# A change to a kernel

A Trainium2 kernel in Tile. Each change is traced through the code before it is run; then its result is given, and at the end why.

## The inputs

From the reference program:

~~~python
D_MODEL = 1024
BATCH = 1
SEQ = 2048
DEPTH = 1
CTX_LEN = 256
GRID_W = 64
ATT_HEADS = 8
ATT_KV_HEADS = 2
ATT_GROUP = ATT_HEADS // ATT_KV_HEADS
ATT_HEAD_DIM = 64
ATT_WIDTH = ATT_HEADS * ATT_HEAD_DIM
ATT_KV_WIDTH = ATT_KV_HEADS * ATT_HEAD_DIM
AXIS_DIM = ATT_HEAD_DIM // 2
ROPE_THETA = 10000.0
Q_BLOCK = 128
HG_HEADS = 4
HG_HEAD_DIM = 128
HG_WIDTH = HG_HEADS * HG_HEAD_DIM
MIX_WIDTH = ATT_WIDTH + HG_WIDTH
CHUNK = 64
D_FF = ((8 * D_MODEL // 3 + 255) // 256) * 256
EPS = 1e-6
IN_SIZES = (ATT_WIDTH, ATT_KV_WIDTH, ATT_KV_WIDTH, HG_WIDTH, HG_WIDTH, HG_WIDTH, HG_WIDTH, HG_WIDTH)
IN_COLS = sum(IN_SIZES)
IN_SPLIT_IDX = tuple(int(v) for v in np.cumsum(IN_SIZES)[:-1])
kernel_name = "hymba_gqa_hgrn2_prefix_dit_block"
_drawn_inputs = setup_inputs
def setup_inputs(seed: int = 0) -> dict:
    key = jax.random.key(seed)
    ks = jax.random.split(key, 17)
    nrm = lambda k, shape, s: jax.random.normal(k, shape, jnp.float32) * s
    return {
        "x": nrm(ks[0], (BATCH, SEQ, D_MODEL), 1.0),
        "c": nrm(ks[1], (BATCH, D_MODEL), 1.0),
        "ctx": nrm(ks[2], (BATCH, CTX_LEN, D_MODEL), 1.0),
        "c_ctx": nrm(ks[3], (D_MODEL,), 1.0),
        "w_mod": nrm(ks[4], (DEPTH, D_MODEL, 6 * D_MODEL), 0.5 * D_MODEL ** -0.5),
        "b_mod": nrm(ks[5], (DEPTH, 6 * D_MODEL), 0.02),
        "g_norm1": 1.0 + nrm(ks[6], (DEPTH, D_MODEL), 0.02),
        "w_in": nrm(ks[7], (DEPTH, D_MODEL, IN_COLS), D_MODEL ** -0.5),
        "g_q": 1.0 + nrm(ks[8], (DEPTH, ATT_HEAD_DIM), 0.02),
        "g_k": 1.0 + nrm(ks[9], (DEPTH, ATT_HEAD_DIM), 0.02),
        "lb_raw": nrm(ks[10], (DEPTH + 1, 2, HG_WIDTH), 0.5),
        "g_hg": 1.0 + nrm(ks[11], (DEPTH, HG_HEAD_DIM), 0.02),
        "w_out": nrm(ks[12], (DEPTH, MIX_WIDTH, D_MODEL), MIX_WIDTH ** -0.5),
        "g_norm2": 1.0 + nrm(ks[13], (DEPTH, D_MODEL), 0.02),
        "w_gu": nrm(ks[14], (DEPTH, D_MODEL, 2 * D_FF), D_MODEL ** -0.5),
        "w_down": nrm(ks[15], (DEPTH, D_FF, D_MODEL), D_FF ** -0.5),
        "g_final": 1.0 + nrm(ks[16], (D_MODEL,), 0.02),
    }
def setup_inputs(seed=0):
    import zlib
    import numpy as np
    out = dict(_drawn_inputs(seed))
    spreads = {}
    factors = {'ctx': 8.0,
     'c_ctx': 7.014,
     'g_norm1': 8.0,
     'g_q': 8.0,
     'g_k': 8.0,
     'lb_raw': 8.0,
     'g_hg': 8.0,
     'g_norm2': 8.0,
     'g_final': 2.861}
    for name, (base, spread) in spreads.items():
        noise = np.random.default_rng([zlib.crc32(name.encode()), seed]).standard_normal(out[name].shape)
        drawn = base * np.exp(spread * noise) if base else spread * noise
        out[name] = __import__('jax').numpy.asarray(drawn.astype(out[name].dtype))
    for name, factor in factors.items():
        out[name] = (out[name] * factor).astype(out[name].dtype)
    return out
~~~

## The kernel

This version passes the check below. Parts that the changes do not touch are left out, as marked.

~~~python
from contextlib import ExitStack
import numpy as np
import concourse.bass as bass
import concourse.tile as tile
from concourse import mybir
from concourse._compat import with_exitstack
F32 = mybir.dt.float32
F32R = mybir.dt.float32r
I32 = mybir.dt.int32
AF = mybir.ActivationFunctionType
ALU = mybir.AluOpType
AX = mybir.AxisListType
P = 128
D = 1024
KT = D // P
T = 2048
NC_TOK = 256
NTOK = T + NC_TOK
# ... lines 19 to 22 left out
NCH = T // P
QSCALE = 128 ** -0.5
ASCALE = 64 ** -0.5
QE = 2
# ... lines 27 to 53 left out
def block_kernel(ctx: ExitStack, tc: tile.TileContext, a: dict, out: bass.AP, dbg=None):
    nc = tc.nc
    PSUM = bass.MemoryType.PSUM
    f32v = lambda t: t.bitcast(F32)
    def pool(stack, name, bufs=1, space=None, side=None):
        kw = dict(name=name, bufs=bufs, reuse_waits="tile", side=side)
        if space is not None:
            kw["space"] = space
        return stack.enter_context(tc.tile_pool(**kw))
    def dram(name, shape):
        return tc.dram_tile(list(shape), F32, name=name)
    modrow = dram("s_mod", [2, 6 * D])
    s_hq = [dram(f"s_hq{h}", [P, T]) for h in range(NH)]
    s_f = [dram(f"s_f{h}", [P, NTOK * 2]) for h in range(NH)]
    s_i = [dram(f"s_i{j}", [NTOK, 256]) for j in range(2)]
    s_g = [dram(f"s_g{j}", [T, 256]) for j in range(2)]
    s_qraw = dram("s_qraw", [2, T, 256])
    s_kraw = dram("s_kraw", [NTOK, P])
# ... lines 72 to 78 stand in the diff
    NHF = NFF // 2
    s_hid = [{n: dram(f"s_hid{j}{n}", [NHF, P, 512]) for n in LEFT} for j in range(2)]
    s_wt = {n: dram(f"s_w{n}", [NHF, P, 512]) for n in RIGHT}
    cst = pool(ctx, "cst")
    identr = cst.tile([P, P], F32R, name="identr")
    ident = f32v(identr)
    with ExitStack() as st:
        ident0 = pool(st, "id0").tile([P, P], F32, name="ident0")
        nc.sync.dma_start(ident0, a["k_ident"])
        nc.vector.tensor_copy(identr, ident0)
    mhalf = cst.tile([P, 8], F32, name="mhalf")
    nc.gpsimd.memset(mhalf, -0.5)
    modc = cst.tile([P, 6, KT], F32, name="modc")
    gcol = cst.tile([P, 2, KT], F32, name="gcol")
    lbc = cst.tile([P, 2, 8], F32, name="lbc")
    def rstd_from(sp, ss, n, width, name, eng=None):
        ms = sp.tile([P, width], F32, tag="ms", name=f"ms_{name}")
        (eng or nc.vector).tensor_scalar(ms, ss, 1.0 / n, EPS, op0=ALU.mult, op1=ALU.add)
# ... lines 97 to 99 left out
    ones = cst.tile([P, 1], F32, name="ones")
    nc.gpsimd.memset(ones, 1.0)
# ... lines 102 to 104 left out
    def columns(sp, ps, name, srcs, dst, tag="rw"):
        n = sum(v.shape[0] for v in srcs)
        rw = sp.tile([P, 512], F32, tag=tag, name=f"rw_{name}", **({"bufs": QE} if tag == "qe" else {}))[:32, :P]
        o = 0
        for v in srcs:
            nc.sync.dma_start(rw[o:o + v.shape[0]], v)
            o += v.shape[0]
        pt = ps.tile([P, 512], F32, tag="t", name=f"pt_{name}")
        nc.tensor.transpose(pt[:, :n], rw[:n], ident[:n, :n])
        nc.vector.tensor_copy(dst, pt[:, :n])
    with ExitStack() as st:
        wmp = pool(st, "wmp", 8)
        sm = pool(st, "sm0", 2)
        ps_m = pool(st, "ps_m", 1, PSUM)
        ps_t = pool(st, "ps_t0", 2, PSUM)
        cc = sm.tile([P, KT, 2], F32, name="cc", bufs=1)
# ... lines 121 to 124 left out
        bcol = sm.tile([P, 2 * KT], F32, name="bcol", bufs=1)
        columns(sm, ps_t, "b", [a["b_mod"][0, :2 * D].rearrange("(k p) -> k p", p=P)], bcol)
        for j in range(8):
            wm = wmp.tile([P, KT, 256], F32, tag="wm", name=f"wm{j}")
            nc.sync.dma_start(wm, w_mod_r[:, :, j * 256:(j + 1) * 256])
            if j in DVE_MOD:
                for r in range(2):
                    acc = sm.tile([P, 256], F32, tag="acc", name=f"acc{j}{r}")
                    nc.vector.tensor_scalar(acc, wm[:, 0, :], sc[:, 0, r:r + 1], None, op0=ALU.mult)
                    for k in range(1, KT):
                        nc.vector.scalar_tensor_tensor(acc, wm[:, k, :], sc[:, k, r:r + 1], acc,
                                                       op0=ALU.mult, op1=ALU.add)
                    for i in range(2):
                        nc.tensor.matmul(pcol[:, 2 * j + i, r:r + 1], acc[:, i * P:(i + 1) * P], ones,
# ... lines 139 to 144 left out
            bm = sm.tile([2, 256], F32, tag="bm2", name=f"bm2{j}")
            nc.vector.tensor_copy(bm, pm[:2, :256])
            for i in range(2):
                nc.tensor.transpose(pcol[:, 2 * j + i, :], bm[:, i * P:(i + 1) * P], ident[:2, :2])
        columns(sm, ps_t, "g", [a["g_norm1"][0].rearrange("(k p) -> k p", p=P),
                                a["g_norm2"][0].rearrange("(k p) -> k p", p=P)],
                gcol.rearrange("p a k -> p (a k)"))
        for r in range(2):
            for which in range(2):
                ks = slice(which * KT, (which + 1) * KT)
                nc.vector.tensor_tensor(modc[:, 2 * r + 1 - which, :], pcol[:, ks, r], bcol[:, ks],
                                        op=ALU.add)
        for v in (0, 2):
            nc.vector.scalar_tensor_tensor(modc[:, v, :], modc[:, v, :], 1.0, gcol[:, 0, :],
                                           op0=ALU.add, op1=ALU.mult)
        lr = sm.tile([P, 2, 8], F32, name="lr", bufs=1)
        columns(sm, ps_t, "lb", [a["lb_raw"][l].rearrange("d (h p) -> (d h) p", p=P) for l in range(2)],
                lr.rearrange("p a k -> p (a k)"))
        lm = sm.tile([P, 8], F32, name="lm", bufs=1)
        nc.vector.tensor_tensor(lm, lr[:, 0, :], lr[:, 1, :], op=ALU.max)
        for l in range(2):
            nc.vector.tensor_tensor(lr[:, l, :], lr[:, l, :], lm, op=ALU.subtract)
        nc.scalar.activation(lr, lr, AF.Exp)
        nc.vector.tensor_tensor(lm, lr[:, 0, :], lr[:, 1, :], op=ALU.add)
        nc.vector.reciprocal(lm, lm)
        for l in range(2):
            nc.vector.tensor_tensor(lbc[:, l, :], lr[:, l, :], lm, op=ALU.mult)
    with ExitStack() as st:
        wst_p = pool(st, "wst", 1, side="right")
        w_pools = [pool(st, "wA", 1), pool(st, "wB", 1, side="right")]
        hTp = pool(st, "hT")
        ev = pool(st, "ev", NEV)
        sm = pool(st, "sm", 4)
# ... lines 178 to 182 left out
        xpp = pool(xp, "xp", 4, side="right")
        xp2 = pool(xp, "xp2", 1, side="right")
        ps_mm = pool(st, "ps_mm", 4, PSUM)
        nchunk = [0]
        def load_w(pieces):
# ... lines 188 to 198 left out
            nc.scalar.activation(wh, ws, AF.Copy)
            if i < 2:
                for q in range(4):
                    ks = slice(2 * q, 2 * q + 2)
                    (nc.vector if q % 2 else nc.gpsimd).tensor_tensor(
                        wl[:, ks, :], ws[:, ks, :], f32v(wh[:, ks, :]), op=ALU.subtract)
            else:
                nc.gpsimd.tensor_tensor(wl, ws, f32v(wh), op=ALU.subtract)
            return wh, wl
        first = []
        with ExitStack() as p1:
            ps_x = pool(p1, "ps_x", 4, PSUM)
            xh = pool(p1, "xh", 2)
            for gr in list(range(1, NTOK // 256)) + [0]:
                if gr == 0:
                    xp.close()
                    hTc = pool(st, "hTc", side="right")
                    hT[0] = [hTc.tile([P, KT, 256], F32R, name=f"hT{w}0") for w in "hl"]
                    xp2 = pool(p1, "xp3", 2, side="right")
                src = a["ctx"][0] if gr == 0 else a["x"][0, (gr - 1) * 256:gr * 256]
# ... lines 219 to 221 left out
                for j in range(2):
                    xt = (xpp if gr else xp2).tile([P, D], F32, tag="xt", name=f"xt{gr}_{j}")
                    nc.sync.dma_start(xt, src[j * P:(j + 1) * P, :])
# ... lines 225 to 228 left out
                    ss = sm.tile([P, 1], F32, tag="ss", name=f"ss{gr}_{j}")
                    nc.scalar.activation(jk, xt, AF.Square, accum_out=ss)
                    rs = rstd_from(sm, ss, D, 1, f"x{gr}_{j}")
                    nc.vector.tensor_scalar(xt, xt, rs, None, op0=ALU.mult)
# ... lines 233 to 238 left out
                for kk in range(KT // 2):
                    pt = ps_x.tile([P, 512], F32, tag="t", name=f"xT{gr}_{kk}")
                    for i in range(2):
                        for j, xt in enumerate(xs):
                            k = 2 * kk + i
                            nc.tensor.transpose(pt[:, i * 256 + j * P:i * 256 + (j + 1) * P],
                                                xt[:, k * P:(k + 1) * P], ident)
                    hh = xh.tile([P, 512], F32, tag="h", name=f"h{gr}_{kk}")
                    for i in range(2):
                        k = 2 * kk + i
                        cs = slice(i * 256, (i + 1) * 256)
                        if kk == 1:
                            nc.scalar.activation(hh[:, cs], pt[:, cs], AF.Identity,
# ... lines 252 to 326 left out
        def tiles_of(ctx_too):
            t = 0
            for b, n in enumerate(sizes):
# ... lines 330 to 333 left out
        def jobs_i(c, w):
            for b, j, t in tiles_of(True):
# ... lines 336 to 338 left out
                nc.scalar.activation(e[:, :256], pm[:, :256], AF.Copy)
                nc.sync.dma_start(s_i[c][t * P:(t + 1) * P, :], e[:, :256])
                yield
        def jobs_g(c, w):
            for b, j, t in tiles_of(False):
# ... lines 344 to 348 left out
                nc.vector.tensor_tensor(e3, e3, ghg[:, None, :].to_broadcast([P, 2, P]), op=ALU.mult)
                nc.sync.dma_start(s_g[c][(t - 2) * P:(t - 1) * P, :], e[:, :256])
                yield
        def jobs_q(c, w):
            for b, j, t in tiles_of(False):
# ... lines 354 to 356 left out
                nc.scalar.activation(e[:, :256], pm[:, :256], AF.Copy)
                nc.sync.dma_start(s_qraw[c, (t - 2) * P:(t - 1) * P, :], e[:, :256])
                yield
        def jobs_kv(_, w):
            tiles = list(tiles_of(True))
            for b, j, t in tiles[2:] + tiles[:2]:
# ... lines 363 to 365 left out
                nc.scalar.activation(e, pm[:, :256], AF.Copy)
# ... lines 367 to 369 left out
        def qk_side(t, c):
# ... lines 371 to 377 left out
            src = s_qraw[c, lt * P:(lt + 1) * P, :] if isq else s_kraw[t * P:(t + 1) * P, :]
            nc.sync.dma_start(raw, src)
            if lt is not None:
                cs = sm.tile([P, 2, 64], F32, tag="cs", name=f"cs{name}", bufs=2)
# ... lines 382 to 385 left out
            ss = sm.tile([P, 4], F32, tag="ss4", name=f"ss{name}")
            nc.vector.tensor_reduce(ss[:, :nh], hv(e[:, :n]), axis=AX.X, op=ALU.add)
            rs = rstd_from(sm, ss[:, :nh], 64, nh, f"q{name}")
            yield
            x = hv(e[:, :n])
            nc.vector.tensor_tensor(x, hv(raw), rs[:, :, None].to_broadcast([P, nh, 64]), op=ALU.mult)
            nc.vector.tensor_tensor(x, x, gqk[:, 0 if isq else 1, None, :].to_broadcast([P, nh, 64]),
                                    op=ALU.mult)
            if lt is not None:
# ... lines 395 to 398 left out
                for g in range(2):
                    for s in range(2):
                        nc.vector.tensor_tensor(
                            y5[:, :, g, s, :], x5[:, :, g, 1 - s, :],
                            sn[:, g, s, :][:, None, :].to_broadcast([P, nh, 16]), op=ALU.mult)
                yield
                nc.gpsimd.tensor_tensor(x, x, cs[:, 0, None, :].to_broadcast([P, nh, 64]), op=ALU.mult)
                nc.vector.tensor_tensor(x, x, y, op=ALU.add)
            yield
            if isq:
                sk = qp.tile([P, 512], F32R, tag="sk", name=f"s{name}", bufs=SK)
                nc.scalar.activation(sk[:, n:], e[:, :n], AF.Copy)
                nc.vector.tensor_tensor(sk[:, :n], e[:, :n], f32v(sk[:, n:]), op=ALU.subtract)
                for _ in range(LAG):
                    yield
                pt = ps_q.tile([P, 512], F32R, tag="pq", name=f"p{name}")
                for i in range(4):
                    half, pr = i // 2, i % 2
                    o = (1 - half) * n + pr * P
                    nc.tensor.transpose(pt[:, i * P:(i + 1) * P], sk[:, o:o + P], identr)
                nc.scalar.activation(sk, f32v(pt), AF.Copy)
                for hh in range(2):
                    nc.sync.dma_start(s_q[c][lt, :, :, hh, :].rearrange("a d x -> d a x"),
                                      f32v(sk[hh * 64:(hh + 1) * 64, :]).rearrange("d (a x) -> d a x", a=2))
                yield
            else:
                sf = qp.tile([P, 512], F32R, tag="sk", name=f"s{name}", bufs=SK)
                sk = sf[:, :256].rearrange("p (g s d) -> p g s d", g=2, s=2)
                nc.scalar.activation(sk[:, :, 0, :], x, AF.Copy)
                nc.vector.tensor_tensor(sk[:, :, 1, :], x, f32v(sk[:, :, 0, :]), op=ALU.subtract)
                for _ in range(LAG):
                    yield
                pt = ps_q.tile([P, 512], F32R, tag="pq", name=f"p{name}")
                for g in range(2):
                    nc.tensor.transpose(pt[:, g * P:(g + 1) * P], sk[:, g].rearrange("p a d -> p (a d)"),
                                        identr)
                nc.scalar.activation(sf[:, :256], f32v(pt[:, :256]), AF.Copy)
                for g in range(2):
                    nc.sync.dma_start(s_k[g][:, t * P:(t + 1) * P], f32v(sf[:, g * P:(g + 1) * P]))
                yield
        side = []
# ... lines 440 to 442 left out
        def pump(n):
            if mqueue and next(mqueue[0], 0) == 0:
                mqueue.pop(0)
            since[0] += 1
            if side and len(active) < n and since[0] >= SP:
                active.append(side.pop(0))
# ... lines 449 to 469 left out
        side += [qk_side(t, None) for t in range(NTOK // P)]
        order = ExitStack()
        order.enter_context(tc.manual_schedule(engines={mybir.EngineType.PE}))
        for i in range(2, len(steps)):
            f, c, _ = steps[i]
            wn = None
            if i in (3, 4):
                side += [qk_side(t + 2, c0) for t in range(NCH) for c0 in (i - 3,)]
# ... lines 478 to 480 left out
            if i == len(steps) - 2:
# ... lines 482 to 484 left out
                nc.vector.scalar_tensor_tensor(modc[:, 4, :], modc[:, 4, :], 1.0, gcol[:, 1, :],
                                               op0=ALU.add, op1=ALU.mult)
            for n, _ in enumerate(f(c, w)):
                if n == 1 and i + 1 < len(steps):
                    wn = load_w(steps[i + 1][2])
                if n >= 2:
                    pump(PUMP)
                    if f in (jobs_hq, jobs_f):
                        pump(PUMP)
            w = wn
        while side or active or mqueue:
            pump(PUMP)
        order.close()
    with ExitStack() as st:
# ... lines 499 to 505 stand in the diff
        hst = ExitStack()
        ps_mx = pool(hst, "ps_mx", 1, PSUM)
        ps_h = pool(hst, "ps_h", 2, PSUM)
        hc = pool(hst, "hc")
        up = pool(hst, "up", 1)
        hp = pool(hst, "hp", 1)
        kp = pool(hst, "kp", 6)
        smh = pool(hst, "smh", 4)
        mask = hc.tile([P, 7, P], I32, name="mask")
        for lv in range(7):
            mf = up.tile([P, P], F32, tag="kt", name=f"mf{lv}", bufs=3)
            nc.sync.dma_start(mf, a["k_mask"][:, lv, :])
            nc.vector.tensor_copy(mask[:, lv, :], mf)
        class Unit:
# ... lines 520 to 534 left out
            def prepare(self):
                h, u, n, F = self.h, self.u, self.n, self.F
                M = up.tile([P, 512], F32, tag="M", name=f"M{h}{u}_0", bufs=4)
                C = up.tile([P, 512], F32, tag="C", name=f"C{h}{u}_0", bufs=4)
# ... lines 539 to 543 left out
                self.M, self.C, self.T = M, C, F
                if u:
                    self.A = kp.tile([P, 512], F32, tag="A", name=f"A{h}{u}", bufs=6)
                    self.Q = kp.tile([P, 2, 512], F32, tag="Q", name=f"Q{h}{u}", bufs=6)
                    self.kk = up.tile([P, 512], F32, tag="o", name=f"kk{h}{u}", bufs=2)
                    nc.gpsimd.tensor_tensor(self.kk, M, C, op=ALU.add)
                    for d in range(2):
                        getattr(nc, QI).tensor_tensor(self.Q[:, 1 - d, :], self.q, F[:, :, d], op=ALU.mult)
            def diagonal(self):
                pa = ps_h.tile([P, 512], F32, tag="h", name=f"pd{self.h}{self.u}")
                for c in range(self.nch):
                    cs = slice(c * P, (c + 1) * P)
                    nc.tensor.matmul(pa[:, cs], self.kk[:, cs], self.q[:, cs], start=True, stop=True)
                nc.scalar.activation(self.A, pa, AF.Copy)
# ... lines 558 to 568 left out
            def level(self, pa=None):
                h, u, n, lv, M, C, Tt = self.h, self.u, self.n, self.lv, self.M, self.C, self.T
                hs = 1 << lv
                nb = n // hs
                if u:
                    nc.vector.copy_predicated(
                        self.A.rearrange("p (c i t) -> p c i t", i=2, t=64),
                        mask[:, lv].rearrange("p (i t) -> p i t", t=64)[:, None].to_broadcast([P, 4, 2, 64]),
                        pa.rearrange("p (c t) -> p c t", t=64)[:, :, None, :].to_broadcast([P, 4, 2, 64]))
# ... lines 578 to 581 left out
                if nb >= 4:
                    nc.gpsimd.tensor_tensor(strided(M2[:], 0, odim), strided(M[:], 0, odim),
                                            strided(Tt[:], 2, [[8, g4], [3, 2], [0, hs]]), op=ALU.mult)
                    idim = [[4 * hs, g4], [hs, 2], [1, hs]]
                    nc.gpsimd.tensor_tensor(strided(C2[:], hs, idim), strided(M[:], hs, idim),
                                            strided(Tt[:], 1, [[8, g4], [5, 2], [0, hs]]), op=ALU.mult)
                    cdim = [[4 * hs, g4], [1, 2 * hs]]
                    nc.scalar.activation(strided(M2[:], hs, cdim), strided(C[:], hs, cdim), AF.Copy)
                    nc.scalar.activation(strided(C2[:], 0, odim), strided(C[:], 0, odim), AF.Copy)
                if u:
# ... lines 592 to 594 left out
                    nc.gpsimd.tensor_tensor(Q4[:, 1, :, 1, :], Q4[:, 1, :, 1, :],
                                            T3[:, :, 0, 0][:, :, None].to_broadcast(sh), op=ALU.mult)
                    nc.gpsimd.tensor_tensor(Q4[:, 0, :, 0, :], Q4[:, 0, :, 0, :],
                                            T3[:, :, 1, 1][:, :, None].to_broadcast(sh), op=ALU.mult)
                T2 = up.tile([P, nb // 2, 2], F32, tag=f"T{lv}", name=f"T{h}{u}_{lv}",
                             bufs=8 if lv == 6 else 2)
                nc.vector.tensor_reduce(T2, Tt[:, :nb, :].rearrange("p (j s) d -> p j d s", s=2),
                                        axis=AX.X, op=ALU.mult)
                self.M, self.C, self.T = M2, C2, T2
                self.lv += 1
            def keys(self, d):
                h, u = self.h, self.u
                pk = ps_h.tile([P, 512], F32, tag="h", name=f"pk{h}{u}{d}")
                for c in range(self.nch):
                    src = (self.M, self.C)[(c + d) % 2]
                    nc.tensor.transpose(pk[:, c * P:(c + 1) * P], src[:, c * P:(c + 1) * P], ident)
                kt = kp.tile([P, 512], F32, tag="kb", name=f"kb{h}{u}", bufs=5) if d else \
                    up.tile([P, 512], F32, tag="kt", name=f"kt{h}{u}", bufs=3)
                nc.scalar.activation(kt[:, :self.n], pk[:, :self.n], AF.Copy)
                self.kt[d] = kt
            def forward(self, V, S):
                ps = ps_h.tile([P, 512], F32, tag="h", name=f"psf{self.h}{self.u}")
                for c in range(self.nch):
                    nc.tensor.matmul(ps[:, c * P:(c + 1) * P], self.kt[0][:, c * P:(c + 1) * P],
                                     V[:, self.t0 // P + c, :], start=True, stop=True)
                for c in range(self.nch):
                    g = self.t0 // P + c
                    if g == 0:
                        nc.vector.tensor_copy(S[:, 1, :], ps[:, :P])
                    else:
                        nc.vector.scalar_tensor_tensor(S[:, g + 1, :], S[:, g, :], self.T[:, c, 0:1],
                                                       ps[:, c * P:(c + 1) * P], op0=ALU.mult, op1=ALU.add)
            def backward(self, V):
                ps = ps_h.tile([P, 512], F32, tag="h", name=f"psb{self.h}{self.u}")
                for c in range(self.nch):
                    nc.tensor.matmul(ps[:, c * P:(c + 1) * P], self.kt[1][:, c * P:(c + 1) * P],
                                     V[:, self.t0 // P + c, :], start=True, stop=True)
                return ps.rearrange("p (c v) -> p c v", v=P)
        class Readout:
# ... lines 634 to 636 left out
            def context(self):
                ps = self.ctx.backward(self.V)
                c = smh.tile([P, P], F32, tag="Sc", name=f"Sc{self.h}", bufs=2)
                nc.scalar.activation(c, ps[:, 0, :], AF.Copy)
                self.state(15, ps[:, 1, :], self.ctx.T[:, 0, 1:2], c)
            def state(self, g, x, coef, add):
                t = self.states[g] = smh.tile([P, P], F32, tag="Sb", name=f"Sb{self.h}_{g}", bufs=8)
                nc.vector.scalar_tensor_tensor(t, x, coef, add, op0=ALU.mult, op1=ALU.add)
            def chain(self, u):
                ps = self.units[u].backward(self.V)
                for c in range(3, -1, -1):
                    g = (u - 1) * 4 + c
                    if g:
                        self.state(g - 1, self.states[g], self.units[u].T[:, c, 1:2], ps[:, c, :])
            def output(self, u):
                h, A, Q = self.h, self.units[u].A, self.units[u].Q
                po = self.po = ps_h.tile([P, 512], F32, tag="h", name=f"po{h}{u}")
                for c in range(3, -1, -1):
                    g = (u - 1) * 4 + c
                    cs = slice(c * P, (c + 1) * P)
                    nc.tensor.matmul(po[:, cs], A[:, cs], self.V[:, g + 2, :], start=True, stop=False)
                    nc.tensor.matmul(po[:, cs], Q[:, 1, cs], self.S[:, g + 2, :], start=False, stop=False)
                    nc.tensor.matmul(po[:, cs], Q[:, 0, cs], self.states.pop(g), start=False, stop=True)
                o = self.o = up.tile([P, 512], F32, tag="o", name=f"o{h}{u}", bufs=2)
                nc.scalar.activation(o, po, AF.Square)
                ss = smh.tile([P, 4], F32, tag="ss4", name=f"sso{h}{u}")
                nc.vector.tensor_reduce(ss, o.rearrange("p (c v) -> p c v", v=P), axis=AX.X, op=ALU.add)
                self.rs = rstd_from(smh, ss, P / QSCALE ** 2, 4, f"o{h}{u}", nc.gpsimd)
                nc.gpsimd.tensor_scalar(self.rs, self.rs, QSCALE, None, op0=ALU.mult)
# ... lines 666 to 668 left out
            def store(self, u):
                o3 = self.o.rearrange("p (c v) -> p c v", v=P)
                nc.vector.tensor_tensor(o3, self.po.rearrange("p (c v) -> p c v", v=P),
                                        self.rs[:, :, None].to_broadcast([P, 4, P]), op=ALU.mult)
                nc.gpsimd.tensor_tensor(o3, o3, self.gt, op=ALU.mult)
                nc.sync.dma_start(s_hg[self.h][(u - 1) * 512:u * 512].rearrange("(c p) v -> p c v", p=P), o3)
        class Recurrence:
            def __init__(self):
# ... lines 677 to 681 left out
                for n in range(4 * NH):
# ... lines 683 to 690 left out
                    elif n % 4 < 3:
# ... lines 692 to 747 left out
            def step(self, r, j):
# ... lines 749 to 751 left out
                if (r, j) in self.plan:
                    f, args = self.plan.pop((r, j))
# ... lines 754 to 764 left out
                pa = ps_h.tile([P, 512], F32, tag="h", name=f"pa{live[0][1].h}{live[0][1].u}{live[0][1].lv}")
                for i, u in live:
                    u.scores(pa[:, i * 256:(i + 1) * 256])
                yield
                for i, u in live:
                    u.level(pa[:, i * 256:(i + 1) * 256])
                    if u.lv == 7:
                        del self.lanes[i]
                yield
        NKT = NTOK // P
        BATCH = 6
        LAGT = 3
        class Item:
# ... lines 778 to 784 stand in the diff
                for dup in range(2):
                    nc.sync.dma_start(f32v(self.qa[dup * 64:(dup + 1) * 64, :]),
# ... lines 787 to 810 stand in the diff
                pm = ps_h.tile([P, 512], F32, tag="h", name=f"pn{self.nm}")
                nc.tensor.transpose(pm[:4, :P], self.neg, ident)
# ... lines 813 to 819 stand in the diff
                if k % 2 == 0:
                    self.pairs[p] = pp.tile([P, 1024], F32, tag="p", name=f"p{self.nm}_{p}")
                s = ps_st.tile([P, 512], F32, tag="s", name=f"s{nm}")
                ks = slice(k * P, (k + 1) * P)
                nc.tensor.matmul(s, KS[self.g][:, ks], self.qa, start=True, stop=False)
# ... lines 825 to 888 stand in the diff
        events = {}
        def at(tick, f, *args):
            events.setdefault(tick, []).append((f, args))
        for n, it in enumerate(items):
            if n:
                at(NKT * (n - 1) - 6, it.load)
                at(NKT * (n - 1) + 4, it.load_low)
                for c, x in enumerate(CHUNKS):
                    at(NKT * (n - 1) + x, it.chunk, c)
                at(NKT * (n - 1) + 14, it.maxima)
        rec = Recurrence()
        STEPS = {0: 0, 1: 1, 3: 2, 4: 3, 6: 4, 7: 5}
        border = ExitStack()
        border.enter_context(tc.manual_schedule(engines={mybir.EngineType.PE}))
# ... lines 903 to 909 stand in the diff
            items[0].chunk(c)
        items[0].maxima()
        for x in sorted(x for x in events if x < 0):
            for f, args in events.pop(x):
                f(*args)
        for x in range(NKT * NIT + 1):
            n, k = divmod(x, NKT)
            item = items[n] if n < NIT else None
            if x % 9 == 0:
                rec.begin(x // 9)
            if item is None:
                assert not rec.lanes and not rec.plan and rec.late is None
                items[-1].products(NKT - BATCH)
# ... lines 923 to 930 left out
                mp = pool(p5, "mp", 2)
                wsp = pool(p5, "wsp", 3)
                ps_y = pool(p5, "ps_y", 2, PSUM)
                ps_mt = pool(p5, "ps_mt", 2, PSUM)
                for k in range(KT):
                    ws = wsp.tile([P, D], F32, tag="ws", name=f"wos{k}")
                    nc.sync.dma_start(ws, a["w_out"][0, k * P:(k + 1) * P, :])
                    nc.scalar.activation(wo[k][0], ws, AF.Copy)
                    (nc.vector if k in WOV else nc.gpsimd).tensor_tensor(
                        wo[k][1], ws, f32v(wo[k][0]), op=ALU.subtract)
                nc.sync.dma_start(gate1, rows_bcast(modrow[0, 2 * D:3 * D]))
                mixed = {}
                def mix_token(t):
# ... lines 944 to 968 stand in the diff
                rec.step(x // 9, j)
                if j != 5:
                    next(rec.beside, 0)
            for f, args in events.pop(x, ()):
                f(*args)
            made = iter(())
            if x % 9 == 8:
                made = rec.round()
                next(made, 0)
            if x % BATCH == LAGT - 1 and x >= BATCH:
# ... lines 979 to 985 stand in the diff
        vA = pool(st, "vA", 8 * KT // 2, side="right")
        tmp = pool(st, "tmp", 10, side="right")
        ps0 = pool(st, "ps0", 4, PSUM, "right")
        t512 = lambda n: tmp.tile([P, 512], F32, tag="x", name=n)
        KH = KT // 2
        raw, V = {}, {}
        serial = [0]
        def slot(pl, dt=F32R):
            serial[0] += 1
            return pl.tile([P, 512], dt, tag="x", name=f"x{serial[0]}")
        def parts(name, src, eng, ph, pl):
            hi, lo = slot(ph), slot(pl)
            nc.scalar.activation(hi, src, AF.Copy)
            eng.tensor_tensor(lo, src, f32v(hi), op=ALU.subtract)
# ... lines 1000 to 1002 left out
        def project_token(t):
            rw = slice(t * P, (t + 1) * P)
            mh, ml = mixed.pop(t)
            xn = [t512(f"xn{t}{hf}") for hf in range(2)]
            x1 = mp.tile([P, D], F32, tag="x1", name=f"x1_{t}")
            ss = sm.tile([P, 2], F32, tag="ss2", name=f"ss2_{t}")
            for hf in range(2):
                cs = slice(hf * 512, (hf + 1) * 512)
                nc.sync.dma_start(xn[hf], a["x"][0, rw, cs])
            for hf in range(2):
                cs = slice(hf * 512, (hf + 1) * 512)
                py = ps_y.tile([P, 512], F32, tag="y", name=f"y{t}_{hf}")
                for k in range(KT):
                    for i, (m, w) in enumerate(((mh, wo[k][0]), (mh, wo[k][1]), (ml, wo[k][0]))):
                        nc.tensor.matmul(py, m[:, k, :], w[:, cs],
                                         start=(k == 0 and i == 0), stop=(k == KT - 1 and i == 2))
                nc.vector.tensor_tensor(x1[:, cs], py, gate1[:, cs], op=ALU.mult)
                nc.vector.tensor_tensor(x1[:, cs], x1[:, cs], xn[hf], op=ALU.add)
                nc.scalar.activation(xn[hf], x1[:, cs], AF.Square, accum_out=ss[:, hf:hf + 1])
                if hf == 0 and (t + 1) % NCH != NCH // 2:
                    mix_token((t + 1) % NCH)
            nc.sync.dma_start(s_x1[rw, :], x1)
            s1 = sm.tile([P, 1], F32, tag="ss", name=f"ss1_{t}")
            nc.vector.tensor_tensor(s1, ss[:, 0:1], ss[:, 1:2], op=ALU.add)
            rs = rstd_from(sm, s1, D, 1, f"x2_{t}")
            for hf in range(2):
                nc.vector.tensor_scalar(xn[hf], x1[:, hf * 512:(hf + 1) * 512], rs, None, op0=ALU.mult)
            return xn
        def normed_block(blk, xns):
            tb = blk % 2
            for k in range(KT):
                pt = ps0.tile([P, 512], F32, tag="b", name=f"nt{blk}_{k}")
                for j in range(4):
                    o = k % 4 * P
                    nc.tensor.transpose(pt[:, j * P:(j + 1) * P], xns[j][k // 4][:, o:o + P], ident)
                r, kr = divmod(k, KT // 2)
                x = slot(vA if blk >= 2 else ep if blk == 0 else vB, F32)
                if blk == 1 and k % 2:
                    nc.scalar.activation(x, pt, AF.Identity, scale=modc[:, 4, k:k + 1], bias=modc[:, 5, k:k + 1])
                else:
                    nc.vector.tensor_scalar(x, pt, modc[:, 4, k:k + 1], modc[:, 5, k:k + 1],
                                            op0=ALU.mult, op1=ALU.add)
# ... lines 1045 to 1052 left out
        def early_sums():
            for (r, tb), (r0, tb0), (r1, tb1) in (((0, 0), (0, 1), (0, 0)), ((0, 1), (1, 1), (0, 1))):
                for k in range(KH):
                    nc.vector.tensor_tensor(raw[r, tb, k], raw[r0, tb0, k], raw[r1, tb1, k], op=ALU.subtract)
                yield
        before = iter(())
# ... lines 1059 to 1072 left out
        wraw = pool(st, "wraw", 2, side="right")
        vB = pool(st, "vB", 6 * KH, side="right")
        ps1 = pool(st, "ps1", 4, PSUM, "right")
        bank = lambda n, p: p.tile([P, 512], F32, tag="b", name=n)
        def build(pair):
            def diff(x, y):
                t = t512(f"d{serial[0]}_{len(V)}")
                nc.vector.tensor_tensor(t, x, y, op=ALU.subtract)
                return t
            if pair == 0:
# ... lines 1083 to 1088 left out
                for r, n in enumerate(("B11", "B21")):
# ... lines 1090 to 1094 left out
            T1 = [raw.pop((0, 0, k)) for k in range(KH)]
# ... lines 1096 to 1099 left out
            for k, t in enumerate(T1):
                nc.vector.tensor_tensor(t, raw[1, 1, k], t, op=ALU.subtract)
# ... lines 1102 to 1104 left out
            for k in range(KH):
                parts("B22", raw.pop((1, 1, k)), nc.gpsimd if pair else nc.vector, vB, vB)
            yield
            T4 = [diff(raw.pop((1, 0, k)), T2.pop(0)) for k in range(KH)]
            for k in range(KH):
                parts("T3", raw.pop((0, 1, k)), nc.vector, vA, vA)
# ... lines 1111 to 1114 left out
        def hidden(pair, side, made):
            with ExitStack() as d1:
# ... lines 1117 to 1119 left out
                def weights(ff):
                    nm = f"{pair}_{ff}"
                    g, u = (wraw.tile([P, KT, P], F32, tag=f"w{ab}", name=f"w{nm}{ab}") for ab in range(2))
                    for ab, w in enumerate((g, u)):
# ... lines 1124 to 1128 left out
                    def parts(n, src, eng):
                        hi, lo = ((wva if n in ("A11", "A12") else wvb).tile([P, H, P], F32R, tag="v", name=f"{n}{x}{nm}")
                                  for x in "hl")
                        nc.scalar.activation(hi, src, AF.Copy)
                        eng.tensor_tensor(lo, src, f32v(hi), op=ALU.subtract)
                        out[n] = hi, lo
                    def total(n, x, y, op):
                        t = wsum.tile([P, H, P], F32, tag="s", name=f"{n}{nm}")
# ... lines 1137 to 1141 left out
                    s1 = total("S1", a21, a22, ALU.add)
                    parts("S1", s1, nc.gpsimd)
                    s2 = total("S2", s1, a11, ALU.subtract)
                    parts("S2", s2, nc.vector)
                    s4 = total("S4", a12, s2, ALU.subtract)
                    parts("S4", s4, nc.vector)
                    s3 = total("S3", a11, a21, ALU.subtract)
# ... lines 1149 to 1151 left out
                def product(acc, w, x, start, stop):
                    for k in range(KH):
                        for i, (wi, xi) in enumerate(((0, 0), (0, 1), (1, 0))):
                            nc.tensor.matmul(acc, w[wi][:, k, :], x[xi][k],
                                             start=(start and k == 0 and i == 0),
                                             stop=(stop and k == KH - 1 and i == 2),
                                             skip_group_check=True)
# ... lines 1159 to 1172 left out
                for n, ff in enumerate(order):
                    half, j = divmod(ff, NHF)
                    nm = f"{pair}_{ff}"
                    ws, W, A, r0 = nxt
                    B, C = (bank(f"p{b}{nm}", ps1) for b in "BC")
# ... lines 1178 to 1240 left out
        def down(pair, side):
            with ExitStack() as d2:
# ... lines 1243 to 1264 left out
                def exact(i):
# ... lines 1266 to 1269 left out
                    for f in range(2):
                        src = t[:, f * 512:(f + 1) * 512]
# ... lines 1272 to 1358 left out
        for _ in todo:
# ... lines 1360 to 1396 left out
~~~

## The check

Each version is built for the chip and then run in the instruction-level simulator with its race detector on. The run must end, and the outputs must be finite and agree with the reference within bounds. A version can fail by a data race, a semaphore race, a deadlock, NaN or inf, wrong values, a read of memory that it has not written, or a refusal by the build. The simulator fills memory that was never written with NaN and refuses most reads of bytes that still belong to an earlier tile. Tile gives a tile its slot at its first write; tiles of one tag take their slots in the order in which the code first writes them, while other ready work may be reordered; a deadlock over slots is found when the kernel is built. The race detector takes semaphore waits and drains, with what follows from them, as order. Queue order serves between TensorE's matmuls and transposes, except in the row-tile case below; on another engine it does not order a compute instruction's write after an earlier compute instruction's read, whatever the distance. It also counts as data races, when nothing orders them, two engines on one PSUM bank and 32-partition quadrant, reads included; two matmuls from different row tiles of one tiling mode into one bank and quadrant; and two Pool instructions in which different Q7 cores both read or both write the same 16 partitions, the cores being counted from each operand's start partition. A wait on an engine's compute instruction covers its earlier compute instructions. Most reads of SBUF or PSUM bytes last written under another tensor's name are refused, padding included.

## Change 1, to the kernel above

~~~diff
--- before.py
+++ after.py
@@ -72,7 +72,7 @@
     s_q = [dram(f"s_q{j}", [NCH, 2, 64, 2, 256]) for j in range(2)]
     s_k = [dram(f"s_k{j}", [P, NTOK]) for j in range(2)]
     s_v = dram("s_v", [NTOK, P])
-    s_att = [dram(f"s_att{j}", [T, 256]) for j in range(2)]
+    s_att = [dram(f"s_att{j}", [256, T]) for j in range(2)]
     s_hg = [dram(f"s_hg{h}", [T, P]) for h in range(NH)]
     s_x1 = dram("s_x1", [T, D])
     s_h2 = [dram(f"s_h2{j}", [P, KT, 512]) for j in range(2)]
@@ -499,7 +499,7 @@
         kvp = pool(st, "kvp", 1, side="right")
         qpl = pool(st, "qpl", 1, side="right")
         sm = pool(st, "sma", 3, side="right")
-        pp = pool(st, "pp", 5, side="right")
+        pp = pool(st, "pp", 6, side="right")
         op = pool(st, "op", 1, side="right")
         ps_st = pool(st, "ps_st", 3, PSUM, side="right")
         ps_av = pool(st, "ps_av", 1, PSUM, side="right")
@@ -778,7 +778,7 @@
             def __init__(self, n, qt, g):
                 self.n, self.qt, self.g = n, qt, g
                 self.nm = f"{qt}_{g}"
-                self.pairs, self.av = {}, None
+                self.pairs, self.sums, self.av = {}, {}, None
             def load(self):
                 self.qa = qpl.tile([P, 512], F32R, tag="qa", name=f"qa{self.nm}", bufs=3)
                 src = s_q[self.g][self.qt]
@@ -787,24 +787,28 @@
                                       src[0].rearrange("d h x -> d (h x)"))
             def load_low(self):
                 self.qb = QB[self.n % 2]
-                nc.sync.dma_start(f32v(self.qb[:64, :]), s_q[self.g][self.qt, 1].rearrange("d h x -> d (h x)"))
+                nc.sync.dma_start(f32v(self.qb[64:, :]), s_q[self.g][self.qt, 1].rearrange("d h x -> d (h x)"))
             def chunk(self, c):
                 if c == 0:
-                    self.mn = sm.tile([P, 4, 3], F32, tag="mn", name=f"mn{self.nm}")
-                s = ps_mx.tile([P, 1024], F32, tag="x", name=f"mx{self.nm}_{c}")
-                K = KS[self.g]
+                    self.mn = sm.tile([P, 4, 5], F32, tag="mn", name=f"mn{self.nm}")
+                s = ps_mx.tile([P, 2, 512], F32, tag="x", name=f"mx{self.nm}_{c}")
+                if self.n in (NCH, NCH + 1):
+                    sides = ((slice(0, P), KS[self.g]),) * 2
+                else:
+                    sides = ((slice(0, 64), KS[self.g]), (slice(64, P), KB))
+                def part(o, h0, k0, n):
+                    for i, (ps, K) in enumerate(sides):
+                        nc.tensor.matmul(s[:, i, o:o + n], self.qa[ps, (h0 + i) * P:(h0 + i + 1) * P],
+                                         K[ps, k0:k0 + n], start=True, stop=True)
                 if c < 8:
-                    h, k0 = c // 2, c % 2 * 1024
-                    for o in range(0, 1024, 512):
-                        nc.tensor.matmul(s[:, o:o + 512], self.qa[:, h * P:(h + 1) * P], K[:, k0 + o:k0 + o + 512],
-                                         start=True, stop=True)
-                    nc.vector.tensor_reduce(self.mn[:, h, c % 2:c % 2 + 1], s, axis=AX.X, op=ALU.min)
+                    h, k = c // 4 * 2, c % 4
+                    part(0, h, k * 512, 512)
+                    nc.vector.tensor_reduce(self.mn[:, h:h + 2, k], s, axis=AX.X, op=ALU.min)
                 else:
-                    for h in range(4):
-                        nc.tensor.matmul(s[:, h * 256:(h + 1) * 256], self.qa[:, h * P:(h + 1) * P], K[:, 2048:],
-                                         start=True, stop=True)
-                    nc.vector.tensor_reduce(self.mn[:, :, 2], s.rearrange("p (h k) -> p h k", h=4),
-                                            axis=AX.X, op=ALU.min)
+                    for h in range(0, 4, 2):
+                        part(h * 128, h, 2048, 256)
+                    nc.vector.tensor_reduce(self.mn[:, :, 4].rearrange("p (h i) -> p i h", i=2),
+                                            s.rearrange("p i (h k) -> p i h k", h=2), axis=AX.X, op=ALU.min)
                     self.neg = sm.tile([P, 4], F32, tag="neg", name=f"neg{self.nm}")
                     nc.vector.tensor_reduce(self.neg, self.mn, axis=AX.X, op=ALU.min)
             def maxima(self):
@@ -813,7 +817,7 @@
                 mr = sm.tile([4, P], F32R, tag="mr", name=f"mr{self.nm}", bufs=2)
                 nc.scalar.activation(mr, pm[:4, :P], AF.Copy)
                 for h in range(4):
-                    nc.sync.dma_start(f32v(self.qb[64:65, h * P:(h + 1) * P]), f32v(mr[h:h + 1, :]))
+                    nc.sync.dma_start(f32v(self.qb[0:1, h * P:(h + 1) * P]), f32v(mr[h:h + 1, :]))
             def scores(self, k):
                 nm = f"{self.nm}_{k}"
                 p = k // 2
@@ -825,64 +829,55 @@
                 nc.tensor.matmul(s, KB[:, ks], self.qb, start=False, stop=True)
                 o = k % 2 * 512
                 nc.scalar.activation(self.pairs[p][:, o:o + 512], s, AF.Exp, scale=-1.0)
-                if k % 2:
+                if k % BATCH == 3:
                     self.add(p)
             def add(self, p):
-                t = self.pairs
-                if p == 3:
-                    self.da = op.tile([P, 1024], F32, tag="da", name=f"da{self.nm}")
-                    nc.vector.tensor_tensor(self.da, t[0], t[3], op=ALU.add)
-                elif p == 6:
-                    nc.vector.tensor_tensor(self.da, self.da, t[6], op=ALU.add)
-                elif p == 2:
-                    self.ga = op.tile([P, 1024], F32, tag="ga", name=f"ga{self.nm}")
-                    nc.gpsimd.tensor_tensor(self.ga, t[1], t[2], op=ALU.add)
-                elif p in (4, 5, 7, 8):
-                    nc.gpsimd.tensor_tensor(self.ga, self.ga, t[p], op=ALU.add)
-                if p == 8:
-                    nc.gpsimd.tensor_tensor(self.ga, self.ga, self.da, op=ALU.add)
-                    self.sum = op.tile([P, 512], F32, tag="sum", name=f"sum{self.nm}")
-                    nc.vector.tensor_tensor(self.sum, self.ga[:, :512], self.ga[:, 512:], op=ALU.add)
+                t = self.sums[p // 3] = op.tile([P, 1024], F32, tag="ps", name=f"ps{self.nm}_{p}")
+                nc.gpsimd.tensor_tensor(t, self.pairs[p - 1], self.pairs[p], op=ALU.add)
             def products(self, k0):
                 if k0 == 0:
                     self.av = ps_av.tile([P, 512], F32, tag="av", name=f"av{self.nm}")
-                for c in range(2):
-                    for k in range(k0, k0 + BATCH):
-                        i = k % 2
-                        o = k % 2 * 512 + c * 256
-                        nc.tensor.matmul(self.av[i * 64:(i + 1) * 64, c * 256:(c + 1) * 256],
+                for k in range(k0, k0 + BATCH):
+                    for i in range(2):
+                        o = k % 2 * 512 + i * 256
+                        nc.tensor.matmul(self.av[i * 64:(i + 1) * 64, :256],
                                          VS[:, k, self.g * 64:(self.g + 1) * 64],
                                          self.pairs[k // 2][:, o:o + 256],
-                                         start=(c == 0 and k < 2), stop=(c == 1 and k >= NKT - 2),
-                                         skip_group_check=True)
+                                         start=(k == 0), stop=(k == NKT - 1), skip_group_check=True)
+                b = k0 // BATCH
+                for n, t in enumerate((self.sums.pop(b), self.pairs[3 * b + 2])):
+                    for o in range(0, 1024, 512):
+                        for i in range(4):
+                            nc.tensor.matmul(self.av[i * 32:(i + 1) * 32, 256:384], one32,
+                                             t[:, o + i * P:o + (i + 1) * P], start=False,
+                                             stop=(b == 2 and n == 1 and o > 0), skip_group_check=True)
                 if k0 + BATCH == NKT:
-                    self.ot = op.tile([P, 512], F32, tag="ot", name=f"ot{self.nm}")
-                    nc.scalar.activation(self.ot, self.av, AF.Copy)
+                    self.li = op.tile([P, P], F32, tag="li", name=f"li{self.nm}")
+                    nc.vector.reciprocal(self.li, self.av[:, 256:384])
+                    self.ot = op.tile([P, 256], F32, tag="ot", name=f"ot{self.nm}")
+                    nc.scalar.activation(self.ot, self.av[:, :256], AF.Copy)
             def finish(self, ps, tag):
-                pl = ps.tile([P, 512], F32, tag=tag, name=f"pl{self.nm}")
-                for c in range(4):
-                    nc.tensor.matmul(pl[:, c:c + 1], self.sum[:, c * P:(c + 1) * P], ones, start=True, stop=True)
-                po = ps.tile([P, 512], F32, tag=tag, name=f"pof{self.nm}")
-                for c in range(4):
-                    nc.tensor.transpose(po[:, c * P:(c + 1) * P], self.ot[:, c * P:(c + 1) * P], ident)
-                li = sm.tile([P, 4], F32, tag="li", name=f"li{self.nm}")
-                nc.vector.reciprocal(li, pl[:, :4])
-                oo = op.tile([P, 4, P], F32, tag="oo", name=f"oo{self.nm}")
-                nc.vector.tensor_tensor(oo, po.rearrange("p (c x) -> p c x", x=P),
-                                        li[:, :, None].to_broadcast([P, 4, P]), op=ALU.mult)
-                fo = op.tile([P, 256], F32, tag="fo", name=f"fo{self.nm}")
-                o5 = oo.rearrange("p (hh pr) (s d) -> p hh pr s d", hh=2, s=2)
-                nc.gpsimd.tensor_tensor(fo.rearrange("p (pr hh d) -> p hh pr d", pr=2, hh=2),
-                                        o5[:, :, :, 0, :], o5[:, :, :, 1, :], op=ALU.add)
-                nc.sync.dma_start(s_att[self.g][self.qt * P:(self.qt + 1) * P, :], fo)
+                pb = ps.tile([P, 512], F32, tag=tag, name=f"pb{self.nm}")
+                for e in range(2):
+                    nc.tensor.matmul(pb[:, e * P:(e + 1) * P], pick[:, e, :], self.li, start=True, stop=True)
+                oo = op.tile([P, 256], F32, tag="oo", name=f"oo{self.nm}")
+                nc.vector.tensor_tensor(oo, self.ot, pb[:, :256], op=ALU.mult)
+                nc.sync.dma_start(s_att[self.g][:, self.qt * P:(self.qt + 1) * P].rearrange("(e p) t -> p e t", p=P),
+                                  oo.rearrange("p (e t) -> p e t", e=2))
         KS = [kvp.tile([P, NTOK], F32R, name=f"K{g}") for g in range(2)]
         KB = kvp.tile([P, NTOK], F32R, name="KB")
         VS = kvp.tile([P, NKT, P], F32, name="VS")
         QB = [qpl.tile([P, 512], F32R, name=f"qb{i}") for i in range(2)]
-        nc.gpsimd.memset(f32v(KB[64:, :]), 0.0)
-        nc.gpsimd.memset(f32v(KB[64:65, :]), -1.0)
+        one32 = kvp.tile([P, 32], F32, name="one32")
+        nc.gpsimd.memset(one32, 1.0)
+        pick = kvp.tile([P, 2, P], F32, name="pick")
+        nc.gpsimd.memset(pick, 0.0)
+        for i in range(4):
+            nc.gpsimd.memset(pick[i * 32:i * 32 + 1, i % 2, i // 2 * 64:(i // 2 + 1) * 64], 1.0)
+        nc.gpsimd.memset(f32v(KB[:64, :]), 0.0)
+        nc.gpsimd.memset(f32v(KB[0:1, :]), -1.0)
         for t in QB:
-            nc.gpsimd.memset(f32v(t[64:, :]), 0.0)
+            nc.gpsimd.memset(f32v(t[:64, :]), 0.0)
         items = [Item(g * NCH + qt, qt, g) for g in range(2) for qt in range(NCH)]
         NIT = len(items)
         CHUNKS = (-3, -1, 0, 2, 3, 5, 7, 9, 11)
@@ -903,7 +898,7 @@
         items[0].load()
         nc.sync.dma_start(f32v(KS[0]), s_k[0])
         items[0].load_low()
-        nc.sync.dma_start(f32v(KB[:64, :]), s_k[0][:64, :])
+        nc.sync.dma_start(f32v(KB[64:, :]), s_k[0][:64, :])
         nc.sync.dma_start(VS, s_v.rearrange("(t p) v -> p t v", p=P))
         nc.sync.dma_start(f32v(KS[1]), s_k[1])
         for c in range(9):
@@ -944,25 +939,25 @@
                     rw = slice(t * P, (t + 1) * P)
                     mx = mp.tile([P, D], F32, tag="mix", name=f"mix{t}")
                     for g in range(2):
-                        nc.sync.dma_start(mx[:, g * 256:(g + 1) * 256], s_att[g][rw, :])
+                        nc.sync.dma_start(mx[:, g * 256:(g + 1) * 256].rearrange("p (c t) -> p c t", t=P),
+                                          s_att[g][:, rw].rearrange("(c p) t -> p c t", p=P))
                     for h in range(NH):
                         nc.sync.dma_start(mx[:, 512 + h * P:512 + (h + 1) * P], s_hg[h][rw, :])
                     mh = mp.tile([P, KT, P], F32R, tag="mh", name=f"mh{t}")
                     ml = mp.tile([P, KT, P], F32R, tag="ml", name=f"ml{t}")
-                    for kk in range(2):
-                        pt = ps_mt.tile([P, 512], F32, tag="t", name=f"mt{t}_{kk}")
-                        for i in range(4):
-                            k = kk * 4 + i
-                            nc.tensor.transpose(pt[:, i * P:(i + 1) * P], mx[:, k * P:(k + 1) * P], ident)
-                        pv = pt.rearrange("p (k t) -> p k t", t=P)
+                    pt = ps_mt.tile([P, 512], F32, tag="t", name=f"mt{t}")
+                    for i in range(4):
+                        nc.tensor.transpose(pt[:, i * P:(i + 1) * P], mx[:, 512 + i * P:512 + (i + 1) * P], ident)
+                    for kk, (src, eng) in enumerate(((mx[:, :512], nc.gpsimd), (pt, nc.vector))):
+                        pv = src.rearrange("p (k t) -> p k t", t=P)
                         nc.scalar.activation(mh[:, kk * 4:kk * 4 + 4, :], pv, AF.Copy)
-                        nc.vector.tensor_tensor(ml[:, kk * 4:kk * 4 + 4, :], pv,
-                                                f32v(mh[:, kk * 4:kk * 4 + 4, :]), op=ALU.subtract)
+                        eng.tensor_tensor(ml[:, kk * 4:kk * 4 + 4, :], pv,
+                                          f32v(mh[:, kk * 4:kk * 4 + 4, :]), op=ALU.subtract)
                     mixed[t] = mh, ml
                 mix_token(NCH // 2)
                 break
             if k == 0 and n == NCH:
-                nc.sync.dma_start(f32v(KB[:64, :]), s_k[1][:64, :])
+                nc.sync.dma_start(f32v(KB[64:, :]), s_k[1][:64, :])
             item.scores(k)
             j = STEPS.get(x % 9)
             if j is not None:
@@ -979,7 +974,7 @@
                 y = x - LAGT + 1 - BATCH
                 items[y // NKT].products(y % NKT)
             next(made, 0)
-            if k == 11 and n:
+            if k == 5 and n:
                 items[n - 1].finish(ps_h, "h")
     with ExitStack() as st:
         sm = pool(st, "smf", 4, side="right")
~~~

### Trace

1. The hunks, in order:
   - `s_att` goes from `[T, 256]` to `[256, T]` (DRAM).
   - `pp` goes from 5 to 6 slots.
   - `Item` gains `sums`.
   - `load_low`, `maxima`, the memsets and the KB loads swap halves: the low q and the high k sit at partitions 64 to 127, and the negated maximum and the -1 row sit at partition 0.
   - `chunk` splits K=128 into two 64-row matmuls, with `s` as `[P, 2, 512]` and `mn` as `[P, 4, 5]`.
   - `add` makes one pair sum per batch (tag `ps`). `products` puts the key sums into `av[:, 256:384]` through `one32`.
   - `finish` uses `pick`, `li` and `oo`.
   - `mix_token` reads `s_att` already transposed.
   - `finish` moves from k = 11 to k = 5.

2. KB and QB halves. Is every row of the second scores matmul defined and paired?
   - `memset(f32v(KB[:64, :]), 0.0)` followed by row 0 at -1.0 fills rows 0 to 63, and the DMA fills `KB[64:, :]` with `s_k[0][:64, :]`.
   - QB rows 0 to 63 are zeroed, row 0 then takes `mr`, and rows 64 to 127 take plane 1 of `s_q`.
   - The product is q_lo·k_hi minus the minimum, the same sum with rows permuted.
   - For item 0, all writers precede the first `scores` in code, and the tensor names are unchanged. Closed.

3. Do the chunk matmuls from two row tiles share a bank?
   - `s[:, i, o:o + n]` strides 512 fp32 in i, which is 2 KiB. PSUM tiles are padded to a bank, so i=0 is one bank and i=1 the next.
   - In trip c=0, rows 0–63 write bank 0 and rows 64–127 write bank 1, for heads 0 and 1. In trip c=5, h=2 and k=1, with the same banks. In trip c=8, `part(0, 0, ...)` and `part(256, 2, ...)` keep i=0 in bank 0 and i=1 in bank 1.
   - Two row tiles never meet in one bank. The Trainium skill's PSUM page makes only that pairing of TensorE writes a collision.
   - Between chunks the single `ps_mx` slot is held by the DVE reduce, so the full-row form at items 16 and 17 is ordered too.

4. Does each half read the right group's keys?
   - `KS[g][:64]` is k_hi, and so is `KB[64:]` for the group currently loaded; `qa` holds q_hi in both halves.
   - KB changes to group 1 at x = 18·16 = 288. Item 15's chunks run at 249 to 263, before it. Item 16's run at 267 to 281, and item 17's at 285 to 299, across the switch; both take the full KS path. Item 18 starts at 303, after it.
   - Leaving out k_lo moves the shift only slightly, and the shift divides out of numerator and denominator alike.

5. The `mn` indices.
   - c from 0 to 7 fill `[h:h+2, 0..3]`. For c=8, `mn[:, :, 4]` viewed as `p i h` has head 2h+i, and `s` holds head h0+i at column h0·128, so the two agree.
   - All 20 entries are written before `neg` reduces them. Shapes match: `[P,2]` from `[P,2,512]`, and `[P,2,2]` from `[P,2,2,256]`.

6. `pairs` and `sums` slots.
   - `k % BATCH == 3` gives k = 3, 9, 15, so p = 1, 4, 7 and keys 0, 1, 2. `products` pops `k0 // 6` and takes pair 2, 5 or 8.
   - `products(0)` runs at x=8, `products(6)` at 14 and `products(12)` at 20. The sums are written at 3, 9 and 15, and by the next item at 21.
   - Each use of the single `ps` slot is read before the next write in code: 8 before 9, 14 before 15, 20 before 21.
   - Pairs: at x=8 scores has allocated pairs 0 to 4, five live, and the products then release three. At x=14 pairs 3 to 7 are live. Six slots suffice, so no cycle forms.

7. Accumulation bits in `av`.
   - At k=0, `start` on `av[0:64, :256]` clears the bank in quadrants 0 and 1, and on `av[64:128, :256]` in quadrants 2 and 3.
   - The key sums use `start=False` at columns 256 to 383. They come after k=0, so the first write overwrites and later ones add.
   - Nothing sets `start` again until the next item. All of these matmuls use 128 rows, so there is one row tile, and the outputs start at 0, 32, 64 and 96.
   - The last `stop` precedes both reads.

8. Do `reciprocal(self.li, self.av[:, 256:384])` on DVE and the ACT copy of `self.av[:, :256]` collide? They read one bank from two engines with no data dependency. Tile keeps bank-level dependencies within a tensor and serializes such a pair, so a wait stands between them.

9. `pick` and head order.
   - Chunk i = 2·hh+pr has its sum in rows 32i to 32i+31. `pick[32i, i%2, (i//2)*64...]` selects row 32i for e=pr and partitions (hh d).
   - `ot` has rows (hh d) and columns (pr t). Stored as `(e p) t`, the row is pr·128+hh·64+d, the old order pr, hh, d.
   - Rows of `li` that are not selected are finite copies of the sums' reciprocals, so zero times them is zero.

10. Pool memsets on `pick`: the whole tile first, then partition 32i.
    - For i=1, the first memset writes partition 32 through core 2, and the second, starting at 32, through core 0. The Trainium skill's GPSIMD page says program order does not order the cores.
    - The bytes overlap, so this write-after-write needs a semaphore wait. Tile tracks write-after-write and makes all semaphores, which supplies the wait provided it does not elide waits on one engine. The printed lines do not show the emitted wait.
    - KB's overlapping memsets both start at partition 0, so the same core writes both; their bytes overlap too, so they need the same wait.

11. `finish` and `mix_token`.
    - `pb` is one bank, with 256 columns written and 256 read. DVE takes one PSUM input.
    - `products(12)` comes at k=2, and `finish` at k=5 is later. `li`, `ot` and `oo` are single slots, reused 18 ticks on.
    - `mx[:, g*256:...]` gets `(c p) t`, so feature tile 2g+c already has features on partitions, as `mh` wants.
    - The Pool subtract reads only SBUF (`mx`, `mh`); the PSUM half goes to DVE, after ACT has written `mh`. All of `mx[:, :1024]` is written before it is read.
    - The call that finishes the last item is in left-out lines.

12. Space.
    - `pp` grows 4 KiB. `op` drops from 15 KiB (4+4+2+2+2+1) to 6.5 KiB (4+0.5+1+1). `pick` and `one32` add about 1.1 KiB.
    - The total falls by over 3 KiB.

13. Weighing. Values, slots, banks and space all close. The riskiest new access is `memset(pick[i * 32:i * 32 + 1, ...])` over the full memset by another Q7 core, closed by Tile's write-after-write wait. A data race there is the main remaining risk; the forecast is that the version passes.

Verdict before the run: it passes the check (chance of passing: 76 in 100).

### Result

The version passed the check. It also gave the right result on a Trainium2 chip.

## Why change 1 passed

A near version produced NaN or inf:

~~~text
NonfiniteError: li1_1_14380 has 32 nonfinite elements, 0.1953125%
~~~

From that version to this one:

~~~diff
--- before.py
+++ after.py
@@ -793,8 +793,10 @@
                     self.mn = sm.tile([P, 4, 5], F32, tag="mn", name=f"mn{self.nm}")
                 s = ps_mx.tile([P, 2, 512], F32, tag="x", name=f"mx{self.nm}_{c}")
-                sides = ((0, KS[self.g]), (1, KB))
+                if self.n in (NCH, NCH + 1):
+                    sides = ((slice(0, P), KS[self.g]),) * 2
+                else:
+                    sides = ((slice(0, 64), KS[self.g]), (slice(64, P), KB))
                 def part(o, h0, k0, n):
-                    for i, K in sides:
-                        ps = slice(i * 64, (i + 1) * 64)
+                    for i, (ps, K) in enumerate(sides):
                         nc.tensor.matmul(s[:, i, o:o + n], self.qa[ps, (h0 + i) * P:(h0 + i + 1) * P],
                                          K[ps, k0:k0 + n], start=True, stop=True)
@@ -861,8 +863,6 @@
                 oo = op.tile([P, 256], F32, tag="oo", name=f"oo{self.nm}")
                 nc.vector.tensor_tensor(oo, self.ot, pb[:, :256], op=ALU.mult)
-                for i in range(2):
-                    nc.sync.dma_start(s_att[self.g][i * P:(i + 1) * P, self.qt * P:(self.qt + 1) * P]
-                                      .rearrange("(e d) t -> d e t", e=2),
-                                      oo[i * 64:(i + 1) * 64, :].rearrange("d (e t) -> d e t", e=2))
+                nc.sync.dma_start(s_att[self.g][:, self.qt * P:(self.qt + 1) * P].rearrange("(e p) t -> p e t", p=P),
+                                  oo.rearrange("p (e t) -> p e t", e=2))
         KS = [kvp.tile([P, NTOK], F32R, name=f"K{g}") for g in range(2)]
         KB = kvp.tile([P, NTOK], F32R, name="KB")
~~~

The riskiest place is the softmax shift while `KB` changes group. `KB` is reloaded with group 1 at `k == 0 and n == NCH`, tick 288. Item 16's nine chunks run at 267 to 281, before it. Item 17's first two run at 285 and 287; its third, at 288, is issued after the load. The line that keeps this right is `if self.n in (NCH, NCH + 1)`: those two items take full rows of `KS[1]`, already group 1.

The near version always read `KB` for the odd side. Item 17 (`qt` 1, `g` 1) therefore took head index 1's minimum over keys 0 to 1023 from group 0's keys. The message names `li1_1`, that item. Of its 128 × 128 elements, 32 are nonfinite, which matches one query of one head, as each head's sum fills 32 rows. Likely the false maximum exceeded the true one so far that every `Exp` underflowed, the sum became 0 and `reciprocal` gave inf. The message does not give the sum. Item 16 read group 0's keys for both odd heads; no message shows what that did.

The rule comes from the code: a shift cancels only while it stays near the true maximum. The older kernel used `K = KS[self.g]` throughout, so the switch could not touch its maxima.

The trace in hindsight. Step 4 decided it. It computed the ticks 267 to 281 and 285 to 299 around 288 and named the full `KS` path, which is exactly what the near version lacked. Step 10's doubt about `pick` is settled for the simulator: its race detector accepted the memset of partition 32 after the full memset, and the chip gave the right result too. Step 8's two readers of the `av` bank and step 3's row tiles in two banks also passed. Step 10 rested on a wait that is not printed, and step 11 left the last item's finishing call to left-out lines.

To carry over. When maxima for a later item are computed ahead from a buffer that is reloaded between groups, list the tick of each such read against the reload, item by item; a shift taken from the other group's keys can leave a softmax sum of zero.
